# A change to a kernel

A Trainium2 kernel in Tile. Each change is traced through the code before it is run; then its result is given, and at the end why.

## The inputs

From the reference program:

~~~python
D_MODEL = 1024
BATCH = 1
SEQ = 512
DEPTH = 1
HG_HEADS = 8
HG_DK = 128
HG_DV = D_MODEL // HG_HEADS
HG_CHUNK = 32
NSA_HEADS = 8
NSA_GROUPS = 2
NSA_REP = NSA_HEADS // NSA_GROUPS
NSA_DK = 128
NSA_DV = 128
CMP_BLOCK = 32
CMP_STRIDE = 16
CMP_HIDDEN = 128
SLC_BLOCK = 64
SLC_TOPK = 16
WINDOW = 512
Q_BLOCK = 64
FORCE_SCORE = 1e4
REL_BUCKETS = 32
REL_MAX_DIST = 128
N_GROUPS = 4
EXP_PER_GROUP = 8
N_EXPERTS = N_GROUPS * EXP_PER_GROUP
TOPK_IN_GROUP = 2
D_EXPERT = D_MODEL // 2
MOE_BLOCK = 128
ALPHA = (2 * DEPTH) ** 0.25
BETA = (8 * DEPTH) ** -0.25
SPLITS = (HG_HEADS * HG_DK, HG_HEADS * HG_DK, HG_HEADS * HG_DV, HG_HEADS * HG_DV,
          NSA_HEADS * NSA_DK,
          NSA_GROUPS * NSA_DK, NSA_GROUPS * NSA_DV,
          NSA_GROUPS * NSA_DK, NSA_GROUPS * NSA_DV,
          NSA_GROUPS * NSA_DK, NSA_GROUPS * NSA_DV,
          3 * NSA_HEADS, D_MODEL, D_MODEL)
D_IN = sum(SPLITS)
CHUNK = 64
N_MIXERS = 4
N_HEADS = 16
HEAD_DIM = D_MODEL // N_HEADS
def setup_inputs(seed=0):
    out = dict(first_inputs(seed))
    for name, value in second_inputs(seed + 1).items():
        if name != "x":
            out[name + "_2"] = value
    return out
def setup_inputs(seed=0):
    import zlib
    import numpy as np
    out = dict(_drawn_inputs(seed))
    spreads = {}
    factors = {'b_in': 5.6,
     'hg_lb_logits': 4.167,
     'hg_norm_w': 4.765,
     'cmp_pos_k': 8.0,
     'cmp_w1_k': 3.786,
     'cmp_b1_k': 64.0,
     'cmp_w2_k': 4.246,
     'cmp_pos_v': 6.76,
     'cmp_b1_v': 34.875,
     'rel_bias': 3.037,
     'router_grp_b': 22.815,
     'router_exp_b': 16.789}
    for name, (base, spread) in spreads.items():
        noise = np.random.default_rng([zlib.crc32(name.encode()), seed]).standard_normal(out[name].shape)
        drawn = base * np.exp(spread * noise) if base else spread * noise
        out[name] = __import__('jax').numpy.asarray(drawn.astype(out[name].dtype))
    for name, factor in factors.items():
        out[name] = (out[name] * factor).astype(out[name].dtype)
    return out
~~~

## The kernel

This version passes the check below. Parts that the changes do not touch are left out, as marked.

~~~python
import math
from contextlib import ExitStack, contextmanager
import numpy as np
import concourse.bass as bass
import concourse.tile as tile
from concourse import mybir
from concourse.masks import make_identity
F32 = mybir.dt.float32
F32R = mybir.dt.float32r
BF = mybir.dt.bfloat16
I32 = mybir.dt.int32
U8 = mybir.dt.uint8
# ... lines 13 to 18 left out
def AP(t, off, ap):
    return bass.AP(tensor=t.tensor, offset=t.offset + off, ap=ap)
# ... lines 21 to 25 left out
    def tile(self, shape, dtype, **kw):
        size = 4 * math.prod(shape[1:])
        n = self.least or (64 if size >= 512 else None)
        return self.pool.tile(shape, dtype, align_bytes=n, **kw)
# ... lines 30 to 33 left out
def consts(g, pool, wpool):
    nc = g.nc
    g.ident = pool.tile([128, 128], F32, name="ident")
# ... lines 37 to 46 left out
        self.tiles, self.h = tiles, h
# ... lines 48 to 54 left out
    def load(self, a, b, src, queue=None):
# ... lines 56 to 72 left out
    def get(self, a, b, src, queue=None):
        return self.split(self.load(a, b, src, queue), a, b)
def mm3(nc, ps, terms):
    n = len(terms)
    for i, (lh, ll, rh, rl) in enumerate(terms):
        nc.tensor.matmul(ps, lh, rh, start=(i == 0), stop=False)
        nc.tensor.matmul(ps, lh, rl, start=False, stop=False)
        last = nc.tensor.matmul(ps, ll, rh, start=False, stop=(i == n - 1))
# ... lines 81 to 84 left out
        for ps, t in zip(pss, terms):
# ... lines 86 to 89 left out
def split(g, hi, lo, src, tmp=None):
    g.nc.scalar.activation(hi, src, AF.Copy)
    g.nc.vector.tensor_tensor(lo, src, hi.bitcast(F32), op=ALU.subtract)
# ... lines 93 to 96 left out
    nc.scalar.activation(junk, x, AF.Square, accum_out=ss)
# ... lines 98 to 105 left out
        ps = [pp.tile([128, 4, 128], F32, name="tps", tag=t, bufs=b) for t, b in ptags[:8 - k0]]
# ... lines 107 to 117 left out
NOV = 16
SWAP, EARLY = 8, 4
def layer_norm_stats(g, pool, x, tag):
    nc = g.nc
    st = pool.tile([128, 2, 6], F32, name=tag + "st", tag=tag + "st", bufs=2)
# ... lines 123 to 149 left out
def route_state(g, pool):
    nc = g.nc
    r = g.route = G()
    r.row = pool.tile([128, 2, 4], F32, name="row")
# ... lines 154 to 157 left out
    r.at = pool.tile([128, 32], I32, name="at")
    r.obase = pool.tile([128, 1], F32, name="obase")
    r.pidx = iota(g, pool, [128, 1], [[0, 1]], "pidx", 1)
class Front:
    def __init__(self, g, pool, work, pp, ptags, x1d, cols, mods, w_rg, w_re, b_rg, b_re):
        nc = g.nc
        self.g, self.pool, self.work, self.pp, self.ptags, self.x1d = g, pool, work, pp, ptags, x1d
# ... lines 165 to 201 left out
        g, pool, pp = self.g, self.work, self.pp
# ... lines 203 to 212 left out
    def stats(self, i, x, total):
# ... lines 214 to 217 left out
        nc.scalar.activation(junk, x, AF.Square, bias=mv[:, 0:1], accum_out=mv[:, 1:2])
# ... lines 219 to 221 left out
    def high(self, i, x, n):
# ... lines 223 to 225 left out
        nc.scalar.activation(g.nhi[:, i], n, AF.Copy)
# ... lines 227 to 233 left out
def router(g, f, pp, ptag, pbufs):
# ... lines 235 to 238 left out
    def first_max(src, n, name):
        m = rp.tile([128, 4], F32, name=name + "m")
        nc.vector.tensor_reduce(m, src, axis=AX.X, op=ALU.max)
        d = rp.tile([128, 4, n], F32, name=name + "d")
        nc.vector.tensor_tensor(d, src, m[:, :, None].to_broadcast([128, 4, n]), op=ALU.subtract)
# ... lines 244 to 262 left out
    for j, oh in enumerate((oh1, oh2)):
# ... lines 264 to 292 left out
    nc.vector.tensor_reduce(r.row, OH, axis=AX.X, op=ALU.add)
    def rest(pool):
        x, ok, dx = (rp.tile([128, 1], F32, name=n) for n in ("swx", "swo", "swd"))
        le, at = gt[:, :, 0], gt[:, :, 1]
# ... lines 297 to 304 left out
        nc.vector.tensor_scalar(at, r.iot[:, 0:32], x, None, op0=ALU.is_equal)
        nc.vector.scalar_tensor_tensor(at, r.iot[:, 0:32], float(SWAP), at, op0=ALU.is_equal, op1=ALU.subtract)
        nc.vector.tensor_scalar(dx, dx, -1.0, None, op0=ALU.mult)
        nc.vector.scalar_tensor_tensor(at, at, dx, r.iot[:, 0:32], op0=ALU.mult, op1=ALU.add)
        nc.vector.tensor_copy(r.at, at)
# ... lines 310 to 314 left out
        for q, first in enumerate((x64, 64.0 * SWAP)):
            nc.vector.tensor_scalar(ro, r.row, first, None, op0=ALU.subtract)
# ... lines 317 to 319 left out
        nc.vector.scalar_tensor_tensor(r.row, ro, dx, r.row, op0=ALU.mult, op1=ALU.add)
        nc.vector.tensor_scalar(x64, ok, -64.0, 64.0, op0=ALU.mult, op1=ALU.add)
        nc.vector.tensor_scalar(ro, r.row, 2047.5, None, op0=ALU.is_gt)
        nc.vector.scalar_tensor_tensor(r.row, ro, x64, r.row, op0=ALU.mult, op1=ALU.add)
        nc.vector.tensor_copy(r.rowi, r.row)
# ... lines 325 to 347 left out
class Stream:
    def __init__(self, g, w1, w3, w2):
        self.g, self.w, self.raws, self.ring, self.n, self.regs = g, (w1, w3, w2), {}, [], 0, {}
    def add(self, kind, n):
        self.ring += [(kind, n)] * n
    def place(self, own=False):
        while True:
            kind, n = self.ring[self.n % len(self.ring)]
            self.n += 1
            if not (own and isinstance(kind, str)):
                return kind, n
    def alloc(self):
        pool, n = self.place(True)
        return pool.tile([128, 2048], F32, tag="xraw", name="xraw", bufs=n)
    def at(self, e):
        if e not in self.regs:
            r = self.g.route
            self.regs[e] = self.g.nc.values_load(r.at[0:1, e:e + 1], engines=[mybir.EngineType.SP], min_val=0, max_val=31,
                                                 skip_runtime_bounds_check_because="a permutation of 0 .. 31")
        return self.regs[e]
    def fetch(self, e, j, h):
        if (e, j, h) in self.raws:
            return
        w = self.w[j][e:e + 1] if e < EARLY else self.w[j][bass.ds(self.at(e), 1)]
        v = w.rearrange("e (p h k) n -> (e h) p (k n)", p=128, h=2)[h]
        sync, ws = self.g.nc.sync, self.g.ws
        kind, n = self.place()
        if kind == "parts":
            t = [ws.pool.tile([128, 1024], F32, tag=x, name=x + "raw", bufs=ws.nhi) for x in ("whi", "wlo")]
            for q in range(2):
                self.last = sync.dma_start(t[q], v[:, 1024 * q:1024 * q + 1024])
        else:
            u = (ws.raw(1, 2048)[:, 0] if kind == "raw" else
                 kind.tile([128, 2048], F32, tag="xraw", name="xraw", bufs=n))
            self.last = sync.dma_start(u, v)
            t = [u[:, 0:1024], u[:, 1024:2048]]
        self.raws[e, j, h] = t
UP = ((0, 0), (1, 0), (0, 1), (1, 1))
def t2_early(g, pool, w1, w3, w2):
    st = g.stream = Stream(g, w1, w3, w2)
    st.add(pool, 5)
    st.add("raw", g.ws.nraw)
    st.order = [x for e in range(4) for x in [(e, j, h) for j, h in UP] + [(e - 1, 2, h) for h in range(2) if e]]
    while st.n < len(st.ring):
        st.fetch(*st.order.pop(0))
def t2_ahead(g):
    st = g.stream
    for n in LATE:
        st.add(g.es2.enter_context(sbuf(g.tc, name="t2late%d" % n, bufs=1, side="right", reuse_waits="tile")), n)
    st.add("parts", g.ws.nhi)
    st.lraw = st.alloc()
    while st.n < len(st.ring):
        st.fetch(*st.order.pop(0))
def t2(g, yscr, x1d, g2, ln2g_, ln2b_, ahead):
    nc, tc, ws, r, st = g.nc, g.tc, g.ws, g.route, g.stream
    alloc, raws = st.alloc, st.raws
    es = g.es2
    with es:
        pp = es.enter_context(tc.tile_pool(name="t2p", bufs=1, space=PSUM))
        ee = es.enter_context(ExitStack())
        eg = ee.enter_context(sbuf(tc, name="t2g", bufs=1, side="right"))
        def gather(nblk, base, between=None):
            n = nblk * 64
            rb = eg.tile([128, 2, 4], F32, name="rb", tag="rb", bufs=2)
            if isinstance(base, int):
                nc.vector.tensor_scalar(rb, r.row, float(-base), None, op0=ALU.add)
            else:
                nc.vector.tensor_scalar(rb, r.row, base, None, op0=ALU.subtract)
            oh = eg.tile([128, 4, n], F32R, name="oh", tag="oh%d" % nblk, bufs=1)
            for i in range(4):
                o1 = eg.tile([128, 256], F32, name="o1", tag="o1", bufs=1)[:, :n]
                nc.vector.tensor_scalar(o1, r.iot[:, :n], rb[:, 0, i:i + 1], None, op0=ALU.is_equal)
                last = nc.vector.scalar_tensor_tensor(oh[:, i], r.iot[:, :n], rb[:, 1, i:i + 1], o1,
                                                      op0=ALU.is_equal, op1=ALU.add)
            if between is not None:
                with tc.issue_after(last.ins):
                    between()
            xg = eg.tile([128, 8 * nblk, 64], F32, name="xg", tag="xg%d" % nblk, bufs=2 if nblk > 1 else 1)
            def step(s):
# ... lines 427 to 434 left out
                for k in range(8 // nblk):
                    dst, src = xg[:, 8 * s + k * nblk:8 * s + k * nblk + nblk], ps[:, k * nblk:k * nblk + nblk]
                    sc, sh = (g.cols2[:, q, 8 // nblk * s + k:8 // nblk * s + k + 1] for q in range(2))
                    if k % 2:
                        nc.vector.tensor_scalar(dst, src, sc, sh, op0=ALU.mult, op1=ALU.add)
                    else:
                        nc.scalar.activation(dst, src, AF.Identity, scale=sc, bias=sh)
            return xg.rearrange("p (k b) n -> p k b n", b=nblk), step
        def up(xs, raw, together=True):
            pss = [pp.tile([128, 512], F32, name="A", tag="A", bufs=3) for _ in xs]
# ... lines 445 to 454 left out
            for ps in pss:
                ts.append(ep.tile([128, 4, 128], F32, name="ab", tag="ab", bufs=2))
                nc.scalar.copy(ts[-1], ps.rearrange("q (p f) -> q f p", f=4))
            return ts
        def act(t):
            gt = pp.tile([128, 4, 128], F32, name="gt", tag="gt", bufs=1)
            for f in range(4):
                nc.tensor.transpose(gt[:, f], t[:, f], g.ident)
# ... lines 463 to 466 left out
        def down(sgs, raw, stores):
            yps = [pp.tile([128, 512], F32, name="yp", tag="yp", bufs=2) for _ in sgs]
            for h in range(2):
                w = raw(2, h)
                for yp, sg in zip(yps, sgs):
                    for ff in range(2):
                        f = 2 * h + ff
                        for nh in range(2):
                            nc.tensor.matmul(yp[64 * nh:64 * nh + 64], sg[:, f], w[ff][:, 512 * nh:512 * nh + 512],
                                             start=(f == 0), stop=(f == 3))
            for yp, store in zip(yps, stores):
# ... lines 478 to 481 left out
                else:
                    for nh in range(2):
                        p = slice(64 * nh, 64 * nh + 64)
                        nc.vector.tensor_tensor(store[:, 512 * nh:512 * nh + 512], yp[p], g2t[p], op=ALU.mult)
        def indirect_weights(ebcol, t):
# ... lines 487 to 490 left out
            ix = ep.tile([128, 2], I32, name="ix", tag="ix", bufs=2)
            nc.vector.tensor_copy(ix, ixf)
            def one(j, h):
                wv = st.w[j].rearrange("e (p h k) n -> (e p h) (k n)", p=128, h=2)
                nc.gpsimd.indirect_dma_start(out=t, out_offset=None, in_=wv,
                                             in_offset=bass.IndirectOffsetOnAxis(ap=ix[:, h:h + 1], axis=0))
# ... lines 497 to 508 stand in the diff
                return raws.pop((e, j, h))
            return get
        def feed(e):
            q, b = e // 4, e % 4
            if e == SWAP - 2:
                xgs[None], step = gather(1, 2048)
                step(0)
            if q == 7:
                return
            if b == 0:
                xgs[q + 1], xgs["step"] = gather(4, (e + 4) * 64)
# ... lines 520 to 528 stand in the diff
                for j, t in enumerate((o1, oh[:, i])):
                    nc.vector.tensor_scalar(t, r.iot[:, 0:128], rb[:, j, i:i + 1], r.c[:, j, i:i + 1],
                                            op0=ALU.is_equal, op1=ALU.mult)
                nc.vector.tensor_tensor(oh[:, i], o1, oh[:, i], op=ALU.add)
            ps = pp.tile([128, 4, 128], F32, name="ohp", tag="gps", bufs=2)
            for i in range(4):
                nc.tensor.transpose(ps[:, i], oh[:, i], g.ident)
# ... lines 536 to 548 stand in the diff
            for i in range(4):
                if i % 2 == 0:
# ... lines 551 to 566 stand in the diff
                nc.vector.tensor_scalar(r.obase, r.obase, 64.0, None, op0=ALU.add)
                ebn = ep.tile([128, NOV], F32, name="ebn", tag="ebn")
                nc.vector.tensor_copy(ebn[:, 0:NOV - 1], r.eb[:, 1:NOV])
                nc.vector.tensor_copy(r.eb[:, 0:NOV - 1], ebn[:, 0:NOV - 1])
                one = indirect_weights(r.eb[:, 0:1], st.lraw)
                xg, step = gather(1, r.obase)
                step(0)
                def store_dyn(y):
# ... lines 575 to 580 left out
                    nc.gpsimd.indirect_dma_start(out=yscr.rearrange("r (h n) -> (r h) n", h=2),
# ... lines 582 to 584 left out
        xgs[0], step = gather(4, 0, lambda: (g.low(), g.rest(eg)))
# ... lines 586 to 589 left out
        g2t = ep.tile([128, 512], F32, name="g2t")
        for nh in range(2):
            nc.gpsimd.dma_start(g2t[64 * nh:64 * nh + 64], AP(g2, 512 * nh, [[0, 64], [1, 512]]))
        def behind(e, ts):
            feed(e)
            return [act(t) for t in ts]
        general()
# ... lines 597 to 617 stand in the diff
        x2 = Parts([g.x_tile(F32) for _ in range(4)], 1)
        with sbuf(tc, name="t2f", bufs=1) as fp:
            g.dg2 = []
# ... lines 621 to 634 stand in the diff
            with tc.issue_after(last.ins):
                ahead()
    return x2
HQ, HF, HI, HGT, NQ = 0, 1024, 2048, 3072, 4096
KC, VC, KS, VS, KW, VW, NG, MGH, MGN = 5120, 5376, 5632, 5888, 6144, 6400, 6656, 6680, 7704
def per_partition(g, cp, lp, pp, lists, name):
    nc = g.nc
# ... lines 642 to 645 left out
    for eng, src, off, cnt, names in lists:
        eng.dma_start(t[r:r + cnt], AP(src, off, [[128, cnt], [1, 128]]))
# ... lines 648 to 650 left out
    ps = pp.tile([128, 512], F32, name="ptp", tag="pj", bufs=3)
    nc.tensor.transpose(ps[:, :rows], t[:rows], g.ident[:rows, :rows])
    nc.scalar.activation(pt, ps[:, :rows], AF.Copy)
    return out
class Ada:
    def __init__(self, g, pool, pp, ptag="pj", pbufs=3):
        self.g, self.pool, self.pp, self.ptag, self.pbufs = g, pool, pp, ptag, pbufs
# ... lines 658 to 682 left out
    def col(self, w, s, v, h, b, dst, gain=None, **kw):
        nc = self.g.nc
        a = yield from self.acc(w, s, v, h, **kw)
        ps = self.pp.tile([128, 512], F32, name="adp", tag=self.ptag, bufs=self.pbufs)
        for j in range(4):
            nc.tensor.matmul(ps[:, j:j + 1], a[:, j * 128:(j + 1) * 128], self.g.ones[:, 0:1], start=True, stop=True)
        nc.vector.tensor_tensor(dst, ps[:, 0:4], b, op=ALU.add)
        if gain is not None:
            nc.vector.scalar_tensor_tensor(dst, dst, 1.0, gain, op0=ALU.add, op1=ALU.mult)
        yield
    def first(self, pool, s, parts):
        nc = self.g.nc
        ps = self.pp.tile([128, 512], F32, name="adp", tag="ho", bufs=1)
        for v, (raws, b, dst, add) in enumerate(parts):
# ... lines 697 to 706 left out
        def last():
            for v, (raws, b, dst, add) in enumerate(parts):
                self.last = nc.vector.scalar_tensor_tensor(dst, ps[:, 4 * v:4 * v + 4], add, b, op0=ALU.add, op1=ALU.add)
        return last
    def row(self, w, s, v, h, b, dst, add, mul=None):
        nc = self.g.nc
        br = self.pool.tile([1, 512], F32, name="br", tag="br", bufs=1)
        nc.gpsimd.dma_start(br, AP(b, v * 1024 + h * 512, [[512, 1], [1, 512]]))
        if mul is not None:
# ... lines 716 to 718 left out
        ps = self.pp.tile([128, 512], F32, name="adr", tag=self.ptag, bufs=self.pbufs)
        nc.tensor.matmul(ps[0:1], self.g.ones[:, 0:1], a, start=True, stop=True)
        nc.vector.scalar_tensor_tensor(br, ps[0:1], add, br, op0=ALU.add, op1=ALU.add)
        if mul is not None:
            nc.vector.tensor_tensor(br, br, mr, op=ALU.mult)
        nc.gpsimd.dma_start(dst[0:1, h * 512:h * 512 + 512], br)
# ... lines 725 to 732 left out
def ada_first(ada, d, m, ca):
    q = []
    for n, v, add in (("g1", 2, 1.0), ("sc2", 4, 1.0), ("sh2", 3, 0.0), ("g2", 5, 1.0)):
        q += [ada.row(d.ada_w[0], ca, v, h, d.ada_b[0], getattr(m, n), add) for h in range(2)]
    return q
def ada_second(ada, d, m, vec, ca2, names):
    q = []
    for n in names:
        for h in range(2):
            c = slice(4 * h, 4 * h + 4)
            if n in ("gm", "gf"):
                v, k = {"gm": (2, 1), "gf": (5, 3)}[n]
                q.append(ada.row(d.ada_w_2[0], ca2, v, h, d.ada_b_2[0], getattr(m, n), 0.0, d.norm_g_2[0, k:k + 1]))
            else:
                v, b, gain = {"Am": (1, "scm", "ng0"), "Bm": (0, "shm", None), "Af": (4, "scf", "ng2"),
                              "Bf": (3, "shf", None)}[n]
                q.append(ada.col(d.ada_w_2[0], ca2, v, h, vec[b][:, c], getattr(m, n)[:, c],
                                 gain=vec[gain][:, c] if gain else None))
    return q
def t1(g, d):
    nc, tc = g.nc, g.tc
    top = ExitStack()
    with top:
        pp = top.enter_context(tc.tile_pool(name="t1p", bufs=1, space=PSUM))
# ... lines 757 to 768 left out
        for i in range(4):
            x = xp.tile([128, 1024], F32, name="x%d" % i)
            nc.sync.dma_start(x, d.x[0, 128 * i:128 * i + 128])
            xs.append(x)
# ... lines 773 to 782 left out
        for h in range(2):
            for v in (0, 1):
                for k in range(2):
                    r = (ws.raw(4, 512) if len(raws) < 3 else
                         xp.tile([128, 4, 512], F32, name="xraw", tag="xraw", bufs=5))
                    nc.sync.dma_start(r, w_ada[:, 4 * k:4 * k + 4, v * 1024 + h * 512:v * 1024 + h * 512 + 512])
                    raws.append(r)
# ... lines 790 to 807 left out
        for k in (4, 5, 6, 7, 0, 1, 2, 3):
            tag, n = ("pj", 3) if k > 3 else (("b0", "hU")[k // 2], 2)
            ps = pp.tile([128, 4, 128], F32, name="tps", tag=tag, bufs=n)
            for i in range(4):
                nc.tensor.transpose(ps[:, i], xs[i][:, k * 128:(k + 1) * 128], g.ident)
            hf[k] = ps.rearrange("p a b -> p (a b)")
            if k > 3:
                t = op_.tile([128, 512], F32, name="xnT", tag="o", bufs=8)
                nc.scalar.activation(t, hf[k], AF.Copy)
                hf[k] = t
        def sums(h):
            c = slice(4 * h, 4 * h + 4)
            return ada.first(xp, ca, [(raws[4 * h + 2 * v:4 * h + 2 * v + 2], vec[n][:, c], dst[:, c], float(v))
                                      for v, (n, dst) in enumerate((("sh1", H1), ("sc1", S1)))])
        last = [sums(0), sums(1)]
        first = ws.split(first, 8, 256)
        with tc.issue_after(ws.last.ins):
            last[0]()
        scaled(0)
        last[1]()
# ... lines 828 to 834 left out
        nc.gpsimd.dma_start(oh, d.onehot)
# ... lines 836 to 840 left out
        for h2 in range(2):
            ps = pp.tile([128, 512], F32, name="vbp", tag="b0", bufs=2)
            nc.tensor.matmul(ps[0:8], rel, oh[:, 512 * h2:512 * h2 + 512], start=True, stop=True)
            nc.scalar.activation(vb[:, 512 * h2:512 * h2 + 512], ps[0:8], AF.Copy)
# ... lines 845 to 849 left out
        with tc.issue_after(ada.last.ins):
# ... lines 851 to 864 left out
        def feat(whi, wlo, f):
            pump()
            ps = pp.tile([128, 512], F32, tag="pj", name="pj", bufs=3)
            s = slice(f * 128, f * 128 + 128)
            mm3(nc, ps, [(whi[:, k, s], wlo[:, k, s], hhi[:, k], hlo[:, k]) for k in range(8)])
            return ps
        def tok(whi, wlo, i, n, ps):
            if i % 2:
                pump()
            s = slice(i * 128, i * 128 + 128)
# ... lines 875 to 889 left out
        nc.gpsimd.dma_start(bv[:, 0, 0:256], AP(b_in, VS, [[0, 128], [1, 256]]))
        nc.gpsimd.dma_start(bv[:, 1], AP(b_in, VW, [[0, 128], [1, 280]]))
# ... lines 892 to 906 left out
        with sbuf(tc, 32, name="t1g", bufs=1) as gp:
# ... lines 908 to 914 left out
            st = gp.tile([128, 512], F32, name="st")
            nc.gpsimd.memset(st, 0.0)
# ... lines 917 to 924 left out
            for pr in range(4):
                bhi = gp.tile([128, 256], F32, name="bhi", tag="bhi", bufs=1)
                nc.gpsimd.dma_start(bhi, AP(b_in, HI + 256 * pr, [[0, 128], [1, 256]]))
# ... lines 928 to 930 left out
                else:
                    pss = [pp.tile([128, 512], F32, tag="pj", name="pj", bufs=3) for _ in range(2)]
                    mm3_by_k(nc, pss, [[(first[0][:, k, s], first[1][:, k, s], hhi[:, k], hlo[:, k]) for k in range(8)]
                                       for s in (slice(0, 128), slice(128, 256))])
                for f in range(2):
# ... lines 936 to 944 left out
                    nc.vector.tensor_copy(st[:, 0::32], ft[:, 0:512:32])
                    nc.vector.memset(ft[:, 0:512:32], 0.0)
                    F = gp.tile([128, 512], F32, name="F", tag="F", bufs=2)
                    nc.vector.tensor_tensor_scan(F, ft[:, 0:512], st, 0.0, op0=ALU.mult, op1=ALU.add)
# ... lines 949 to 953 left out
                    nc.vector.tensor_tensor(AP(K, 128, [p0, [640, 4], [160, 4], [1, 32]]), kv,
# ... lines 955 to 961 left out
                    nc.vector.tensor_tensor(AP(K, 0, [p0, [640, 4], [160, 4], [1, 32]]), kv,
# ... lines 963 to 969 left out
                    fs.append((F, K, P, P4))
                qw = ws.get(8, 256, w_in[:, :, HQ + 256 * pr:HQ + 256 * pr + 256])
                qs = []
                for f in range(2):
# ... lines 974 to 980 left out
                    qs.append((qin, qx))
# ... lines 982 to 991 left out
                for f in range(2):
# ... lines 993 to 995 left out
                    gs.append(sg)
                side_proj(pr)
                for f in range(2):
# ... lines 999 to 1001 left out
                    kt = pp.tile([128, 3, 128], F32, name="kt", tag="b0", bufs=2)
                    for tt in range(3):
                        nc.tensor.transpose(kt[:, tt], K[:, tt, 4], g.ident)
                    ku = gp.tile([128, 3, 128], F32, name="ku", tag="ku", bufs=2)
                    nc.scalar.activation(ku, kt, AF.Copy)
                    A = pp.tile([128, 4, 128], F32, name="hA", tag="b0", bufs=2)
                    am = attm[h % 2]
                    for c in range(4):
                        n = 32 * c + 32
                        for tt in range(4):
                            q0 = 128 * tt + 32 * c
                            nc.tensor.matmul(A[0:n, tt, 32 * c:n], K[:, tt, c, 0:n], qin[:, q0:q0 + 32],
                                             start=True, stop=True)
                        nc.vector.copy_predicated(am[0:n, :, 32 * c:n],
                                                  mask[0:n, None, 32 * c:n].to_broadcast([n, 4, 32]), A[0:n, :, 32 * c:n])
# ... lines 1017 to 1024 left out
                    for tt in range(3):
                        S2 = gp.tile([128, 128], F32, name="S", tag="S", bufs=3)
                        if S is None:
# ... lines 1028 to 1034 left out
                    on = gp.tile([128, 4, 128], F32, name="on", tag="on", bufs=1)
                    for tt in range(4):
                        nc.scalar.activation(on[:, tt], o[:, tt], AF.Square, accum_out=ss[:, tt:tt + 1])
                    nc.scalar.activation(ss, ss, AF.Sqrt, bias=g.eps6, scale=1.0 / 128)
                    nc.vector.reciprocal(ss, ss)
                    oT = pp.tile([128, 4, 128], F32, name="oT", tag="b0", bufs=2)
                    for tt in range(4):
                        nc.scalar.activation(on[:, tt], o[:, tt], AF.Copy, scale=ss[:, tt:tt + 1])
                        nc.tensor.transpose(oT[:, tt], on[:, tt], g.ident)
# ... lines 1044 to 1046 left out
                    outs[0].append(ob)
        with sbuf(tc, name="t1c", bufs=1) as cpo:
# ... lines 1049 to 1051 left out
            for nm, col, w1, w2, pos, b1 in cmps:
# ... lines 1053 to 1060 left out
                st_.append((kt, w2t, pr_))
            w1ts = []
            for nm, col, w1, w2, pos, b1 in cmps:
# ... lines 1064 to 1067 left out
                w1ts.append(w1t)
            wg = ws.load(8, 24, w_in[:, :, NG:NG + 24])
            wgs = cpo.tile([128, 8, 48], F32R, name="wgs")
            nc.scalar.activation(wgs[:, :, 0:24], wg, AF.Copy)
            nc.vector.tensor_tensor(wgs[:, :, 24:48], wg, wgs[:, :, 0:24].bitcast(F32), op=ALU.subtract)
            II = cpo.tile([48, 24], F32, name="II48")
            nc.vector.tensor_tensor(II, g.ident[0:48, 0:24], g.ident[0:48, 24:48], op=ALU.add)
# ... lines 1075 to 1080 left out
            nc.scalar.activation(gsb, gps[0:48], AF.Copy)
# ... lines 1082 to 1087 left out
            for br, (nm, col, w1, w2, pos, b1) in enumerate(cmps):
                kt, w2t, pr_ = st_[br]
                ps = pp.tile([128, 512], F32, name="posp", tag="b0", bufs=2)
                nc.tensor.transpose(ps[:, 0:32], pr_, g.ident[0:32, 0:32])
# ... lines 1092 to 1094 left out
                for f in range(2):
                    src = AP(kt, 512 * f, [list(kt.ap[0]), [1, 32], [16, 31]])
                    nc.vector.tensor_tensor(bl[:, :, f], src, post[:, :, None].to_broadcast([128, 32, 31]),
# ... lines 1098 to 1104 left out
                ps = pp.tile([128, 512], F32, name="c2p", tag="b0", bufs=2)
# ... lines 1106 to 1114 left out
        with sbuf(tc, name="t1q", bufs=1) as qp:
            zt = qp.tile([128, 512], F32, name="zt")
            nc.gpsimd.memset(zt, 0.0)
            def zeros(r0, n):
                nc.gpsimd.dma_start(g.yscr[r0:r0 + n].rearrange("p (a n) -> p a n", n=512),
                                    zt[0:n, None].to_broadcast([n, 2, 512]))
            ev = [0]
            def evac(dst, src):
                ev[0] += 1
                if ev[0] % 2:
                    nc.vector.tensor_copy(dst, src)
                else:
                    nc.scalar.activation(dst, src, AF.Copy)
            for pr in range(4):
                qw = ws.get(8, 256, w_in[:, :, NQ + 256 * pr:NQ + 256 * pr + 256])
                qT = qp.tile([128, 2, 512], F32, name="qT", tag="qT", bufs=2)
                for f in range(2):
                    nc.vector.tensor_scalar(qT[:, f], feat(*qw, f), vec["nq"][:, 2 * pr + f:2 * pr + f + 1],
                                            -(128.0 ** -0.5), op0=ALU.add, op1=ALU.mult)
                for f in range(2):
                    h = 2 * pr + f
# ... lines 1136 to 1143 stand in the diff
                    sp_ = pp.tile([128, 4, 31], F32, name="scp", tag="b0", bufs=2)
                    for i in range(4):
                        nc.tensor.matmul(sp_[:, i], qT[:, f, 128 * i:128 * i + 128], kcmp[:, gg],
                                         start=True, stop=True)
                    sc = qp.tile([128, 4, 31], F32, name="sc", tag="sc", bufs=2)
                    nc.vector.tensor_tensor(sc, sp_, AP(W, 481, [list(W.ap[0]), [128, 4], [-16, 31]]), op=ALU.add)
                    sm = qp.tile([128, 2, 4], F32, name="sm", tag="sm", bufs=2)
# ... lines 1151 to 1157 left out
                    ctp = pp.tile([128, 512], F32, name="ctp", tag="b0", bufs=2)
                    for i in range(4):
                        nc.tensor.transpose(ctp[0:31, 128 * i:128 * i + 128], sc[:, i], g.ident)
# ... lines 1161 to 1164 left out
                    last = ("kw", 3)
                    for br, (kn, vn) in enumerate((("ks", "vs"), ("kw", "vw"))):
                        for i in range(4):
# ... lines 1168 to 1175 left out
                            nc.scalar.activation(P[:, :n], P[:, :n], AF.Exp, scale=-1.0, bias=mn[:, 0:1],
                                                 accum_out=mn[:, 1:2])
# ... lines 1178 to 1181 left out
                            tp = pp.tile([128, 4, 128], F32, name="tp", tag="b0", bufs=2)
                            for j in range(i + 1):
                                nc.tensor.transpose(tp[:, j], P[:, 128 * j:128 * j + 128], g.ident)
                            PT = qp.tile([128, 4, 128], F32, name="PT", tag="PT", bufs=2)
                            evac(PT[:, 0:i + 1], tp[:, 0:i + 1])
                            for j in range(i + 1):
                                nc.tensor.matmul(o[:, 128 * i:128 * i + 128], vv[vn][:, j, 128 * gg:128 * gg + 128],
                                                 PT[:, j], start=False, stop=((kn, i) == last and j == i))
                    ob = np_.tile([128, 512], F32, name="n", tag="n", bufs=8)
                    nc.scalar.activation(ob, o, AF.Copy)
                    outs[1].append(ob)
# ... lines 1193 to 1201 left out
        with sbuf(tc, name="t1mm", bufs=1) as tp_:
# ... lines 1203 to 1206 left out
            for q, (p, tag) in enumerate(((op_, "o"), (np_, "n"))):
                for k in range(8):
# ... lines 1209 to 1214 left out
                    lo2[q].append(lo)
            for c in range(4):
                ts = []
                for q, (col, nm, wb) in enumerate(((MGH, "mgh", wbh), (MGN, "mgn", wbn))):
                    w = ws.get(8, 256, w_in[:, :, col + 256 * c:col + 256 * c + 256])
                    sgs = []
                    for f in range(2):
# ... lines 1222 to 1224 left out
                        sgs.append(sg)
                    wh, wl = ws.get(8, 256, wb[:, :, 256 * c:256 * c + 256])
                    for f in range(2):
                        ps = pp.tile([128, 512], F32, tag="pj", name="pj", bufs=3)
                        s = slice(f * 128, f * 128 + 128)
# ... lines 1230 to 1232 left out
                    ts.append(sgs)
# ... lines 1234 to 1239 left out
def finish_t1(g, d, pp, mhi, mlo, em):
# ... lines 1241 to 1243 left out
    def x_tile(dtype):
        first = dtype == F32R and not g.xt[dtype]
        pool, kw = (early, {}) if first else (g.xpool, {"tag": "xt", "bufs": 4})
        g.xt[dtype].append(pool.tile([128, 1, 1024], dtype, name="xt", **kw))
# ... lines 1248 to 1260 left out
    def bcast(src, name):
        t = xp.tile([128, 1024], F32, name=name)
        nc.sync.dma_start(t, AP(src, 0, [[0, 128], [1, 1024]]))
        return t
    G1, l1g, l1b = bcast(m.g1, "G1"), bcast(d.ln1_g[0], "l1g"), bcast(d.ln1_b[0], "l1b")
    raw.append(ws.load(8, 256, wo[:, :, 768:1024]))
    g.cols2 = early.tile([128, 2, 8], F32, name="cols")
    f = Front(g, xk, xp, pp, ("ho", 1, "b0", 2), g.x1d, g.cols2, (m.sc2, m.sh2),
# ... lines 1269 to 1272 left out
    tot = xp.tile([128, 4, 5], F32, name="tot")
    tot2 = xp.tile([128, 4], F32, name="tot2")
    xss = []
    def product(i, c):
        s, cs, xi = slice(128 * i, 128 * i + 128), slice(256 * c, 256 * c + 256), x1[:, i]
        ps = pp.tile([128, 256], F32, tag="pj", name="pj", bufs=3)
        hi, lo = w[c]
        last = mm3(nc, ps, [(mhi[:, k, s], mlo[:, k, s], hi[:, k], lo[:, k]) for k in range(8)])
# ... lines 1281 to 1284 left out
        t = tot[:, i]
        q = c + (c == 3)
        nc.vector.scalar_tensor_tensor(xi[:, cs], xi[:, cs], 2.0 ** 0.25, y, op0=ALU.mult, op1=ALU.add,
                                       accum_out=t[:, q:q + 1])
        if c == 2:
            nc.vector.tensor_scalar(t[:, 3:4], t[:, 0:1], t[:, 1:2], t[:, 2:3], op0=ALU.add, op1=ALU.add)
        if c == 3:
            xs = xp.tile([128, 1024], F32, name="ax", tag="ax", bufs=2)
            layer_norm(g, xp, xi, t[:, 3:5], l1g, l1b, xs, "l1", tot2[:, i:i + 1])
            xss.append(xs)
        return last
    for c in range(2):
# ... lines 1297 to 1300 left out
        w.append(ws.split(raw[2 + c], 8, 256))
# ... lines 1302 to 1312 left out
    for i, c in ((0, 2), (1, 2), (0, 3), (1, 3), (2, 2), (2, 3), (3, 2), (3, 3)):
        mm = product(i, c)
        if (i, c) == (1, 2):
            with tc.issue_after(mm.ins):
# ... lines 1317 to 1319 left out
    for q in (2, 3):
        with tc.issue_after(f.last_sqrt.ins):
# ... lines 1322 to 1340 left out
def t3(g, x2, raws, w_qkv, w_o, w_in, w_out, out):
    nc, tc, ws, mod = g.nc, g.tc, g.ws, g.mod
    es = ExitStack()
    with es:
        pp = es.enter_context(tc.tile_pool(name="t3p", bufs=1, space=PSUM))
# ... lines 1346 to 1359 left out
        with es2:
# ... lines 1361 to 1366 left out
            nc.vector.tensor_copy(identb, g.ident)
# ... lines 1368 to 1370 left out
            with tc.issue_after(g.last_sqrt.ins):
                pre = nc.scalar.preload_act_table_set("natural_log_exp_and_others")
            ks = [ap.tile([128, 4, 512], F32R, name="k%d" % j) for j in range(2)]
            for k in ks:
                for b in range(2):
                    other = slice(64 - 64 * b, 128 - 64 * b)
# ... lines 1377 to 1381 left out
            def proj_qk(n):
                whi, wlo = weights(n)
                pss = [pp.tile([128, 512], F32, tag="pj", name="pj", bufs=3) for _ in range(2)]
                terms = [[(whi[:, k, s], wlo[:, k, s], hhi[:, k], hlo[:, k]) for k in range(8)]
                         for s in (slice(0, 128), slice(128, 256))]
# ... lines 1387 to 1393 left out
                for b in range(2):
                    own, other = (slice(64 * x, 64 * x + 64) for x in (b, 1 - b))
                    nc.scalar.activation(q[own, b], pss[0][own], AF.Copy, scale=0.125)
                    nc.vector.scalar_tensor_tensor(q[other, b], pss[0][own], 0.125, q[own, b].bitcast(F32),
                                                   op0=ALU.mult, op1=ALU.subtract)
                for b in range(2):
                    own, other = (slice(64 * x, 64 * x + 64) for x in (b, 1 - b))
                    nc.scalar.activation(k[own, b], pss[1][own], AF.Copy)
                    if b:
                        nc.vector.tensor_copy(k[other, b], pss[1][own])
                    else:
                        nc.scalar.activation(k[other, b], pss[1][own], AF.Copy)
                    nc.vector.tensor_tensor(k[own, 2 + b], pss[1][own], k[own, b].bitcast(F32), op=ALU.subtract)
                return q, k
            def proj_v(n):
                whi, wlo = weights(n)
                v = ap.tile([128, 4, 256], F32, name="v", bufs=2)
                for i2 in range(2):
                    ps = pp.tile([128, 2, 256], F32, tag="pj", name="pj", bufs=3)
                    for j in range(2):
                        s = slice((2 * i2 + j) * 128, (2 * i2 + j) * 128 + 128)
                        mm3(nc, ps[:, j], [(hhi[:, k, s], hlo[:, k, s], whi[:, k], wlo[:, k]) for k in range(8)])
                    nc.scalar.activation(v[:, 2 * i2:2 * i2 + 2], ps, AF.Copy)
                return v
            ev = [0]
            def attn(grp, f, q, k, v):
                at = [ap.tile([128, 10, 128], F32, name="aT", tag="aT", bufs=4) for _ in range(2)]
                for i, hs in ((0, (0, 1)), (1, (0, 1)), (2, (0,)), (3, (0,)), (3, (1,)), (2, (1,))):
# ... lines 1422 to 1426 left out
                    s = slice(128 * i, 128 * i + 128)
                    for b, r in enumerate(hs):
# ... lines 1429 to 1439 left out
                    for b in range(nb):
                        c = slice(b * n, b * n + n)
                        nc.vector.tensor_tensor_scan(rest[:, c][:, ::-1], one0[:, 512 - n:][:, ::-1], e[:, c][:, ::-1],
                                                     0.0, op0=ALU.mult, op1=ALU.add)
                    r3 = rest.rearrange("p (b n) -> p b n", b=nb)
                    nc.vector.tensor_tensor(r3, z, r3, op=ALU.subtract)
                    a = e
                    nc.scalar.activation(a, rest, AF.Exp)
                    for b, r in enumerate(hs):
                        tp = pp.tile([128, 4, 128], F32, tag="tr", name="tr", bufs=1)
# ... lines 1450 to 1468 stand in the diff
                v = proj_v(3 * grp + 1)
                attn(grp, 0, q, k, v)
                attn(grp, 1, *proj_qk(3 * grp + 2), v)
        eh.close()
        if True:
            def out_stage(bp, wfetch, terms, nk, gv, rsname, dst_fn):
                G_ = bp.tile([128, 1024], F32, name="G", tag="G")
                nc.gpsimd.dma_start(G_, AP(gv, 0, [[0, 128], [1, 1024]]))
                y = bp.tile([128, 4, 1024], F32, name="y", tag="y")
                ss = bp.tile([128, 4, 2], F32, name="yss", tag="yss")
                for nh in range(2):
                    c = slice(nh * 512, nh * 512 + 512)
# ... lines 1481 to 1486 left out
                    k, late = 0, []
                    while k < nk:
                        kn = min(4, nk - k if nk - k < 8 else nk - k - 8 or 4)
                        whi, wlo = wfetch(k, kn, nh)
                        for kk in range(kn):
                            if k >= nk - 8 and nh:
                                late.append((k + kk, whi[:, kk], wlo[:, kk]))
# ... lines 1494 to 1497 left out
                    for i in range(4):
                        for t in late:
                            mm(t[0], i, *t[1:])
                        junk = bp.tile([128, 512], F32, name="yjunk", tag="yjunk", bufs=2)
                        nc.scalar.activation(junk, ps[i], AF.Square, accum_out=ss[:, i, nh:nh + 1])
                        nc.vector.tensor_tensor(y[:, i, c], ps[i], G_[:, c], op=ALU.mult)
                        if nh:
# ... lines 1505 to 1517 left out
            out_stage(bp, lambda k, kn, nh: ws.get(kn, 512, wo_v[:, k:k + kn, nh * 512:nh * 512 + 512]),
                      lambda k, i: (ohi[:, k, 128 * i:128 * i + 128], olo[:, k, 128 * i:128 * i + 128]),
                      8, mod.gm, "rs1", lambda i: dg.append(rms_diag(g, cp, x2[:, i], i)))
# ... lines 1521 to 1527 left out
            for c in range(11):
                gh, gl = ws.get(8, 256, wi_v[:, :, c * 256:c * 256 + 256])
                uh, ul = ws.get(8, 256, wi_v[:, :, 2816 + c * 256:2816 + c * 256 + 256])
                for f in range(2):
                    s = slice(f * 128, f * 128 + 128)
# ... lines 1533 to 1548 left out
            out_stage(bp, lambda k, kn, nh: ws.get(kn, 512, wf_v[:, k:k + kn, nh * 512:nh * 512 + 512]),
# ... lines 1550 to 1557 left out
def bucket_onehot():
# ... lines 1559 to 1563 left out
    oh = np.zeros((33, 1024), np.float32)
    oh[np.where(dist < 0, 32, b), np.arange(1024)] = 1
    return oh
def program(tc, d, out):
# ... lines 1568 to 1570 left out
    with sbuf(tc, 32, name="c", bufs=1) as cp, sbuf(tc, 256, name="w", bufs=1, side="right", reuse_waits="tile") as wp, \
            tc.tile_pool(name="dd", bufs=1, space=DRAM) as dp, ExitStack() as g.xo_:
# ... lines 1573 to 1576 left out
        g.yscr = dp.tile([(32 + NOV) * 64, 1024], F32, name="yscr")
# ... lines 1578 to 1580 left out
        for j, n in enumerate(("g1", "sc2", "sh2", "g2", "gm", "gf")):
# ... lines 1582 to 1586 left out
        x2 = t2(g, g.yscr, g.x1d, m.g2, d.ln2_g[0], d.ln2_b[0],
                lambda: raws.extend(t3_ahead(g, d.sb_w_qkv_2[0])))
        t3(g, x2, raws, d.sb_w_qkv_2[0], d.sb_w_o_2[0], d.ffn_w_in_2[0], d.ffn_w_out_2[0], out[0])
def kernel(**inputs):
# ... lines 1591 to 1595 left out
    host["onehot"] = bucket_onehot()
# ... lines 1597 to 1604 left out
~~~

## The check

Each version is built for the chip and then run in the instruction-level simulator with its race detector on. The run must end, and the outputs must be finite and agree with the reference within bounds. A version can fail by a data race, a semaphore race, a deadlock, NaN or inf, wrong values, a read of memory that it has not written, or a refusal by the build. The simulator fills memory that was never written with NaN and refuses most reads of bytes that still belong to an earlier tile. Tile gives a tile its slot at its first write; tiles of one tag take their slots in the order in which the code first writes them, while other ready work may be reordered; a deadlock over slots is found when the kernel is built.

## Change 1, to the kernel above

~~~diff
--- before.py
+++ after.py
@@ -497,12 +497,10 @@
                 return t[:, 0:1024], t[:, 1024:2048]
             return one
         def store_at(row):
-            if row == 29 * 64:
-                return y29.append
-            if 1920 <= row < 2048:
-                return ylast[row - 1920:row - 1856]
+            if 1792 <= row < 2048:
+                return lasts[row // 128 - 14][1][row % 128:row % 128 + 64]
             return lambda y: nc.gpsimd.dma_start(yscr[row:row + 64].rearrange("r (h n) -> h r n", h=2), y)
-        xgs, y29 = {}, []
+        xgs, lasts = {}, []
         def raw(e):
             def get(j, h):
                 st.fetch(e, j, h)
@@ -520,9 +518,9 @@
             xgs["step"](b)
         def sources(e):
             return [(xgs[e // 4], e % 4)] + ([(xgs[None], 0)] if e == SWAP else [])
-        def onehot_last():
+        def onehot(q):
             rb = eg.tile([128, 2, 4], F32, name="rb", tag="rb", bufs=2)
-            nc.vector.tensor_scalar(rb, r.row, -30.0 * 64, None, op0=ALU.add)
+            nc.vector.tensor_scalar(rb, r.row, -128.0 * q, None, op0=ALU.add)
             oh = eg.tile([128, 4, 128], F32, name="ohl", tag="oh4", bufs=1)
             for i in range(4):
                 o1 = eg.tile([128, 256], F32, name="o1", tag="o1", bufs=1)[:, 0:128]
@@ -536,13 +534,9 @@
             t = alloc()
             oht = t[:, 0:512].rearrange("p (i n) -> p i n", i=4)
             nc.scalar.copy(oht, ps)
-            return oht, t[:, 512:1536]
+            lasts.append((oht, t[:, 512:1536]))
         def late():
             xa, yy, last = [], [], []
-            DG = alloc()[:, 0:1024].rearrange("p (i n) -> p i n", n=128)
-            for i in range(4):
-                for j in range(2):
-                    nc.vector.tensor_scalar(DG[:, 2 * i + j], g.ident, r.c[:, j, i:i + 1], None, op0=ALU.mult)
             def go(f, **kw):
                 with tc.issue_after(last[-1].ins) if last else ExitStack():
                     last.append(f(**kw))
@@ -551,16 +545,26 @@
                     t = alloc().rearrange("p (i n) -> p i n", i=2)
                     xa += [t[:, 0], t[:, 1]]
                 go(nc.gpsimd.dma_start, out=xa[i], in_=x1d[128 * i:128 * i + 128])
+            for i in range(4):
                 t = alloc().rearrange("p (j n) -> p j n", j=2)
                 for j in range(2):
                     go(nc.gpsimd.indirect_dma_start, out=t[:, j], out_offset=None, in_=yscr,
                        in_offset=bass.IndirectOffsetOnAxis(ap=r.rowi[:, j, i:i + 1], axis=0))
                 yy.append(t)
-                if i == 1:
-                    lnt = alloc()
-                    for q, v in enumerate((ln2g_, ln2b_)):
-                        go(nc.gpsimd.dma_start, out=lnt[:, 1024 * q:1024 * q + 1024], in_=AP(v, 0, [[0, 128], [1, 1024]]))
-            return lnt[:, 0:1024], lnt[:, 1024:2048], xa, yy, last[-1], DG
+            lnt = alloc()
+            for q, v in enumerate((ln2g_, ln2b_)):
+                go(nc.gpsimd.dma_start, out=lnt[:, 1024 * q:1024 * q + 1024], in_=AP(v, 0, [[0, 128], [1, 1024]]))
+            return lnt[:, 0:1024], lnt[:, 1024:2048], xa, yy, last[-1]
+        def combine(q, i, tot=None):
+            oht, y = lasts[q]
+            for nh in range(2):
+                s = slice(512 * nh, 512 * nh + 512)
+                ps = pp.tile([128, 512], F32, name="cps", tag="A", bufs=3)
+                nc.tensor.matmul(ps, oht[:, i], y[:, s], start=True, stop=True)
+                last = nc.vector.scalar_tensor_tensor(xa[i][:, s], xa[i][:, s], 1.0 if q else 2.0 ** 0.25, ps,
+                                                      op0=ALU.mult, op1=ALU.add,
+                                                      **({} if tot is None else {"accum_out": tot[:, nh:nh + 1]}))
+            return last
         def general():
             nrun = nc.values_load(r.nov[0:1, 0:1], min_val=0, max_val=NOV - 1)
             with tc.For_i(0, nrun, 1):
@@ -597,21 +601,21 @@
         s_ = behind(0, up(sources(0), raw(0)))
         for e in range(32):
             ts = up(sources(e + 1), raw(e + 1)) if e < 31 else None
-            if e == 30:
-                for h in range(2):
-                    st.fetch(e, 2, h)
-                with tc.issue_after(st.last.ins):
-                    late_store = nc.sync.dma_start(yscr[1856:1920].rearrange("r (h n) -> h r n", h=2), y29[0])
-                with tc.issue_after(late_store.ins):
-                    for h in range(2):
-                        st.fetch(31, 2, h)
             down(s_, raw(e), [store_at(64 * e), store_at(2048)][:len(s_)])
             if ts:
                 s_ = behind(e + 1, ts)
+            if e == 27:
+                for q in (14, 15):
+                    onehot(q)
+                ln2g, ln2b, xa, yys, last = late()
             if e == 29:
-                oht, ylast = onehot_last()
+                for i in range(4):
+                    combine(0, i)
             if e == 30:
-                ln2g, ln2b, xa, yys, last, DG = late()
+                for i in range(4):
+                    for j in range(2):
+                        nc.vector.scalar_tensor_tensor(xa[i], yys[i][:, j], r.c[:, j, i:i + 1], xa[i],
+                                                       op0=ALU.mult, op1=ALU.add)
         with tc.issue_after(g.pins[0][0].ins):
             nc.scalar.preload_act_table_set("sqrt_and_others")
         ee.close()
@@ -621,14 +625,7 @@
             for i in range(4):
                 a = xa[i]
                 tot = fp.tile([128, 2], F32, name="tot", tag="tot", bufs=4)
-                for nh in range(2):
-                    s = slice(512 * nh, 512 * nh + 512)
-                    ps = pp.tile([128, 512], F32, name="cps", tag="A", bufs=3)
-                    nc.tensor.matmul(ps, oht[:, i], ylast[:, s], start=True, stop=False)
-                    for j in range(2):
-                        nc.tensor.matmul(ps, DG[:, 2 * i + j], yys[i][:, j, s], start=False, stop=(j == 1))
-                    nc.vector.scalar_tensor_tensor(a[:, s], a[:, s], 2.0 ** 0.25, ps, op0=ALU.mult, op1=ALU.add,
-                                                   accum_out=tot[:, nh:nh + 1])
+                combine(1, i, tot)
                 layer_norm(g, fp, a, tot, ln2g, ln2b, x2[:, i], "l2")
                 g.dg2.append(rms_diag(g, fp, x2[:, i], i, g.xpool, ("ljunk2", 1)))
                 g.pins.append((g.last_sqrt, g.last_dg))
@@ -1136,8 +1133,8 @@
                     gg = h // 4
                     W = qp.tile([128, 897], F32, name="W", tag="W", bufs=2)
                     with tc.issue_after(nc.gpsimd.dma_start(W, AP(g.vbias, 1024 * h, [[1, 128], [1, 897]])).ins):
-                        if h == 1:
-                            zeros(1920, 128)
+                        if h < 2:
+                            zeros(1792 + 128 * h, 128)
                         if h > 1:
                             for q in range(2):
                                 zeros(1792 + 160 * h + 80 * q, 80)
@@ -1450,19 +1447,19 @@
                         for j in range(i + 1):
                             nc.tensor.transpose(tp[:, j], a[:, b * n + j * 128:b * n + j * 128 + 128], g.ident)
                         ev[0] += 1
-                        b0 = i * (i + 1) // 2
-                        dst = at[r][:, b0:b0 + i + 1]
-                        if ev[0] % 2:
-                            nc.vector.tensor_copy(dst, tp[:, 0:i + 1])
-                        else:
-                            nc.scalar.activation(dst, tp[:, 0:i + 1], AF.Copy)
+                        for dst, src in [(at[r][:, i:i + 3 * min(i, 2) + 1:3], tp[:, 0:min(i, 2) + 1])] + (
+                                [(at[r][:, 7], tp[:, 3])] if i == 3 else []):
+                            if ev[0] % 2:
+                                nc.vector.tensor_copy(dst, src)
+                            else:
+                                nc.scalar.activation(dst, src, AF.Copy)
                 op = pp.tile([128, 512], F32, tag="pv", name="pv", bufs=1)
-                for i in range(4):
-                    for j in range(i + 1):
-                        for r in range(2):
-                            c = 128 * f + 64 * r
-                            nc.tensor.matmul(op[64 * r:64 * r + 64, 128 * i:128 * i + 128], v[:, j, c:c + 64],
-                                             at[r][:, i * (i + 1) // 2 + j], start=(j == 0), stop=(j == i))
+                for j in range(4):
+                    for r in range(2):
+                        c = 128 * f + 64 * r
+                        blocks = at[r][:, 4 * j:3 * j + 4] if j < 3 else at[r][:, 7:8]
+                        nc.tensor.matmul(op[64 * r:64 * r + 64, 128 * j:], v[:, j, c:c + 64],
+                                         blocks.rearrange("p a b -> p (a b)"), start=(j == 0), stop=(j == 3))
                 split(g, ohi[:, 2 * grp + f], olo[:, 2 * grp + f], op)
             for grp in range(4):
                 q, k = proj_qk(3 * grp)
~~~

### Trace

1. Hunks in order.
- `store_at`: rows 1792..2047 now go to `lasts[...]`; `y29` is gone.
- `onehot(q)`: shift `-128.0 * q`; tags `rb`, `oh4`, `o1`, `gps`; one `alloc()` per call.
- `late()`: `DG` gone; `x1d` loads first, then the `yscr` gathers, then `lnt`.
- `combine`: new, PSUM tag `A`, read-modify-write of `xa`.
- Expert loop: the explicit fetches and `late_store` are removed; `onehot`/`late` move to e == 27, `combine(0, i)` to e == 29, the `yys` adds to e == 30.
- Tail: `combine(1, i, tot)`.
- `zeros`: rows 1792..2047.
- `attn`: new block order in `at`, wider matmuls.

2. Attention blocks. Does `at[r][:, i:i + 3 * min(i, 2) + 1:3]` collide? i=0 gives 0; i=1 gives 1,4; i=2 gives 2,5,8; i=3 gives 3,6,9 plus 7. These are ten distinct blocks of ten. Block (i,j) sits at i+3j, so key j needs 4j..3j+3: 0..3, 4..6, 8..9, and 7 for j=3. `4 * j:3 * j + 4` gives exactly those, and the widths 512, 384, 256, 128 equal `128 * j:`. The layout is correct.

3. Flags: `start=(j == 0)` writes all 512 columns of one bank, for r=0 in quadrants 0 and 1, for r=1 in quadrants 2 and 3. The Trainium skill's PSUM page limits the clear to the bank and the quadrants written, so r=1's start leaves r=0's bits. Later j add where bits are set. The stop flag has no effect on the data by that page. Closed.

4. Store indices: e=28 gives 1792//128-14=0, rows 0:64; e=29 gives list 0, rows 64:128; e=30 and 31 give list 1. `lasts` is filled at the end of e=27, before `down` of 28. Names are in time.

5. Zeros: h=0 covers 1792..1919, h=1 covers 1920..2047. h=2 starts at 2112, h=7 ends at 3072, and 2048..2111 comes from `store_at(2048)` at e=8. Every row below 1792 is stored by e ≤ 27. Thus the gathers placed after `down(27)` read written rows, and nothing is stored to `yscr` afterwards. The removed `late_store` needs no replacement.

6. Arithmetic: `combine(0)` forms 2^0.25·x + part 14, the e=30 loop adds both weighted gathers, and `combine(1)` scales by 1.0, adds part 15 and gives `tot`. `onehot` carries `r.c`, and tokens landing in rows 1792..2047 gather zeros. `combine(0)` at e=29 follows `down(28)` and `down(29)`, which fill both halves of `y`. The values are right.

7. Tags in `eg`: the last `gather(4, ...)` comes at feed(24), its step(3) at feed(27), called in loop e=26. `oh4` is therefore free for `onehot(14)`, and its transposes free it for `onehot(15)`. PSUM `A` with three buffers: up(30) is evacuated before `combine(0)` in code order. That closes.

8. Slots of the stream ring. `place` walks a fixed ring; each `fetch` takes one position, and `alloc` skips the string kinds. New allocations after e=27, in order: `lasts[0]`, `lasts[1]`, two for `xa`, four for `yy`, one `lnt`, nine in all. Fetches that follow in code: e=28 takes up(29) 4 and down(28) 2; e=29 takes 6; e=30 takes 6; e=31 takes 2. That is 20 fetches.
Earlier, one allocation preceded only eight fetches, and the other eight came after every fetch.

9. Do the 20 fetches come round to held positions? Nine plus twenty is 29 tiles of 2048·4 = 8 KiB, or 232 KiB per partition. The SBUF page gives 224 KiB active, about 208 usable, so the ring has fewer than 29 positions and the walk must revisit the nine. Beside the ring live `g.nhi` (16 KiB), one low tile in `early` (4), the four `xt` slots of `g.xpool` (16), which the other three low tiles share with the `x_tile`s, `xg4` twice (16), `oh4` (4), `xg1`, `o1`, `g2t` and `ab`. About 14 to 17 ring positions is a fair estimate, including `ws.nraw` and `ws.nhi` string ones. `LATE`, `nraw` and `nhi` are left out, so the exact count cannot be formed.

10. When are the nine released? `lasts[0]` after `combine(0)`, past fetch 12. The `yy` tiles after the e=30 adds, past fetch 18. `lasts[1]`, both `xa` tiles and `lnt` only in the tail, past fetch 20. With 14 positions and a span of nine, the walk returns to `lasts[0]`'s position by about fetch 6, then `lasts[1]`, `xa` and `yy` by fetch 13.

11. Could a revisiting fetch still find room? A position names only a pool with `bufs=n`, so a pool with one unheld slot can recycle it. The nine are consecutive non-string positions out of 5 + sum(LATE). With several string positions in a ring of about 14 to 17, at most a few own-pool slots stay free, in consecutive positions. They can serve only neighbouring pools, so some pool (five early slots, or one of the late ones) is likely wholly held. A weight tile for expert 28, 29, 30 or 31 assigned there waits for a release by `combine(0)`, the `yys` adds or the tail.

12. Following that wait: `combine(0)` needs `down(29)`, the e=30 adds stand behind `down(30)` in code, and the tail's `combine(1)` needs `down(31)` through `lasts[1]`. Those `down`s need the weights that cannot be fetched. Reordering ready work does not help, as tiles of a tag are first written in code order. For `lasts[1]` the cycle is a true data dependency: its release needs `down(31)`, and `xa` and `lnt` last as long.

13. Weighing: indices, zero rows, PSUM groups and sums close. The exposed place is nine long-lived tiles put into the weight ring with 20 fetches still to come; the wrap follows from the size of SBUF, and a wholly held pool is likely though not provable from the printed lines. The forecast is a slot deadlock found at build; the escape is that every revisited pool keeps a free slot.

Verdict before the run: it deadlocks (chance of passing: 36 in 100).

### Result

The version deadlocked.

~~~text
DeadlockException: Deadlock detected!
Tile xraw_9683 (needed by I-9684, InstDMACopy from kernel.py::382) is waiting for a slot of tag 'xraw' (without tag= or offset=, a tile's tag is its name) of pool 't2raw' (bufs=5); all of that tag's slots are held by xraw_9579, xraw_9605, xraw_9607, xraw_9610, xraw_9613.
If the tiles on a line above must be live at the same time, raise bufs= for their tag or give some of them another tag.
  line 1598, in kernel: with tile.TileContext(nc) as tc:
~~~

## Trying a fix

Steps 10 to 12 found it: `t2raw` (bufs=5) is wholly held by both `lasts` tiles, both `xa` tiles and `yy[0]`, so fetch tile xraw_9683 starves. `late()` must follow every fetch, including expert 31's `down` pair; only the `lasts` stay early, leaving three slots.

~~~diff
--- before.py
+++ after.py
@@ -608,9 +608,10 @@
                 for q in (14, 15):
                     onehot(q)
+            if e == 30:
+                for h in range(2):
+                    st.fetch(31, 2, h)
                 ln2g, ln2b, xa, yys, last = late()
-            if e == 29:
                 for i in range(4):
                     combine(0, i)
-            if e == 30:
                 for i in range(4):
                     for j in range(2):
~~~

Two long-lived tiles now face the 20 fetches, and no fetch follows the seven allocations of `late()`. Even if those return to `t2raw`, `combine(0, i)` frees `lasts[0]` and the adds free `yy`; `lasts[1]`, two `xa` tiles and `lnt` make four of five. The risks are left-out lines of `up` that might need more than three slots at once, and a second fault in the untested attention or sums. A pass is likely. Chance of passing: 80 in 100.

The patched version passed the check.

The run confirms that the deadlock is gone and that the left-out lines of `up` work with the slots left; it was not on a chip. The patch cures the fault for the check, giving up the loads and gathers before e == 30 and `combine(0, i)` at e == 29. "`late()` must follow every fetch" is too strong: giving its seven tiles slots that no later fetch needs would also break the cycle.

## Why change 1 failed

The rule comes from the code and the message: a tile may hold its slot past a later fetch that draws on the same pool only if another slot of that pool is free for that fetch, or a slot is released without needing that fetch or one behind it.

In the original kernel one allocation preceded eight fetches. The other eight came after the last fetch, because `st.fetch(31, 2, h)` had been pulled ahead of `late()`.

On a chip. The build stops while the instructions are being ordered, so no program exists and nothing reaches a chip.

The trace in hindsight. Steps 8 to 12 decided it, and their counts hold: 2 + 2 + 4 + 1 = 9 tiles; 6 + 6 + 6 + 2 = 20 fetches; releases after fetches 12, 18 and 20; 1 tile before 8 fetches in the original.

Steps 9 to 11 rested on left-out lines: `LATE`, `nraw` and `nhi` give the ring's length, and "About 14 to 17 ring positions" was an estimate. Whether a pool would be wholly held was left open, and the message settled it. The block layout, zero rows and sums of steps 2 to 7 also stand in the patched version, which passed.

To carry over. When long-lived tiles are moved earlier in a ring that later loads also walk, count the loads still to come and ask, for each of them, whether its pool has a free slot or gets one back without needing that load or one behind it.
